# A change to a kernel

A Trainium2 kernel in Tile for eight cores. Each change is traced through the code before it is run; then its result is given, and at the end why.

## The inputs

From the reference program:

~~~python
D_MODEL = 1024
BATCH = 1
SEQ = 256
DEPTH = 1
RET_HEADS = 8
RET_DK = 64
RET_DV = 128
RET_CHUNK = 128
DIFF_HEADS = 8
DIFF_DK = 64
DIFF_DV = 2 * DIFF_DK
Q_BLOCK = 128
EPS = 1e-6
RET_QK = RET_HEADS * RET_DK
RET_V = RET_HEADS * RET_DV
DIFF_QK = DIFF_HEADS * 2 * DIFF_DK
DIFF_V = DIFF_HEADS * DIFF_DV
IN_SPLITS = (RET_QK, RET_QK, RET_V, RET_V, DIFF_QK, DIFF_QK, DIFF_V, DIFF_V, D_MODEL, D_MODEL)
N_IN = 2 * RET_QK + 2 * RET_V + 2 * DIFF_QK + 2 * DIFF_V + 2 * D_MODEL
DEPTH_2 = 2
N_A = DEPTH_2 // 2
N_B = DEPTH_2 - N_A
N_HEADS = 16
HEAD_DIM = D_MODEL // N_HEADS
D_FF = 2816
CONV_WIDTH = 31
RMS_EPS = 1e-6
LN_EPS = 1e-5
HALF_STEP = 0.5
_drawn_inputs = setup_float32
def setup_float32(seed=0):
    out = dict(first_inputs(seed))
    for name, value in second_inputs(seed + 1).items():
        if name != "x":
            out[name + "_2"] = value
    return out
def setup_float32(seed=0):
    import zlib
    import numpy as np
    out = dict(_drawn_inputs(seed))
    spreads = {}
    factors = {'ret_norm_g': 8.0,
     'diff_q_norm_g': 8.0,
     'diff_k_norm_g': 8.0,
     'diff_lq1': 200.0,
     'diff_lk1': 46.352,
     'diff_lq2': 8.0,
     'diff_lk2': 8.0,
     'diff_sub_norm_g': 8.0,
     'ffn1_norm_2': 5.305,
     'mix_norm_2': 4.666,
     'ffn2_norm_2': 6.256,
     'conv_b_pw1_2': 32.222,
     'conv_b_dw_2': 22.959,
     'conv_ln_g_2': 19.764,
     'conv_ln_b_2': 39.9,
     'conv_b_pw2_2': 28.198,
     'kv_norm_2': 18.5,
     'final_norm_2': 25.778}
    for name, (base, spread) in spreads.items():
        noise = np.random.default_rng([zlib.crc32(name.encode()), seed]).standard_normal(out[name].shape)
        drawn = base * np.exp(spread * noise) if base else spread * noise
        out[name] = __import__('jax').numpy.asarray(drawn.astype(out[name].dtype))
    for name, factor in factors.items():
        out[name] = (out[name] * factor).astype(out[name].dtype)
    return out
def setup_inputs():
    return {k: jnp.asarray(v).astype(jnp.bfloat16) for k, v in setup_float32(0).items()}
~~~

## The kernel

This version passes the check below. Parts that the changes do not touch are left out, as marked.

~~~python
import math
import ml_dtypes
import numpy as np
import concourse.bass as bass
from concourse import mybir
ALL = ("core_a", "core_b", "hbm")
BF = mybir.dt.bfloat16
F16 = mybir.dt.float16
F32 = mybir.dt.float32
OP = mybir.AluOpType
AF = mybir.ActivationFunctionType
AX = mybir.AxisListType
GROUPS = [list(range(8))]
def input_shard_spec():
    return {
# ... lines 16 to 26 left out
        "conv_w_dw_2": (None, None, ALL),
        "conv_b_dw_2": (None, ALL),
        "conv_ln_g_2": (None, ALL),
        "conv_ln_b_2": (None, ALL),
        "conv_w_pw2_2": (None, ALL, None),
        "attn_w_q_2": (None, None, ALL),
        "attn_w_o_2": (None, ALL, None),
    }
# ... lines 35 to 45 stand in the diff
        lg = math.log1p(-(2.0 ** (-5.0 - h)))
        d = (p[None, :] - p[:, None]).astype(np.float64)
        rtab[h, :, 0:128] = np.exp((d + 128) * lg) * 0.125
        rtab[h, :, 128:256] = np.where(d >= 0, np.exp(np.maximum(d, 0) * lg), 0.0) * 0.125
        slope = 2.0 ** (-(h + 1))
        e = (p[:, None] - p[None, :]).astype(np.float64)
# ... lines 52 to 61 stand in the diff
    V, S, T, G = nc.vector, nc.scalar, nc.tensor, nc.gpsimd
    consts_np, rtab_np, btab_np = _tables()
    d_const = nc.inline_tensor(consts_np, name="ktab_const")
    d_rtab = nc.inline_tensor(rtab_np, name="ktab_ret")
# ... lines 66 to 71 left out
    ):
        def W(shape, dt, name):
            return wp.tile(shape, dt, name=name)
        ov_next = [0, 0]
        def O(shape, dt, name, late=0):
            size = int(np.prod(shape[1:])) * mybir.dt.size(dt)
            off = ov_next[late]
            ov_next[late] = off + (size + 31) // 32 * 32
            return ov.tile(shape, dt, name=name, offset=off)
        def psA(shape, dt=F32):
            return pp.tile(shape, dt, name="psA", tag="A", bufs=3)
        def psB(shape, dt=F32):
            return pp.tile(shape, dt, name="psB", tag="B", bufs=3)
# ... lines 85 to 121 stand in the diff
                out=tile_ap,
                in_=src[:, bass.ds(pid * mul + off, n)].rearrange("(k p) c -> p k c", p=128),
            )
        w_qk_r = O([128, 8, 128], BF, "w_qk_r")
        w_qkd = O([128, 8, 256], BF, "w_qkd")
        w_v = O([128, 8, 256], BF, "w_v")
        w_gt = O([128, 8, 256], BF, "w_gt")
        w_mg = O([128, 8, 256], BF, "w_mg")
# ... lines 130 to 140 left out
        for t in range(2):
            nc.sync.dma_start(out=xo[16 * t:16 * t + 16, :], in_=ins["x"][0, bass.ds(pid * 16 + 128 * t, 16), :])
        wcols(w_gt[:, :, 0:128], w_in[0], 2048, 128)
        wcols(w_gt[:, :, 128:256], w_in[0], 6144, 128)
        wcols(w_mg[:, :, 0:128], w_in[0], 7168, 128)
        wcols(w_mg[:, :, 128:256], w_in[0], 8192, 128)
        w_ro = O([128, 8, 128], BF, "w_ro")
        w_do = O([128, 8, 128], BF, "w_do")
        nc.sync.dma_start(out=w_ro[:], in_=ins["ret_w_o"][0].rearrange("(k p) c -> p k c", p=128))
# ... lines 150 to 217 stand in the diff
            h = sp.tile(shape, F32, name="rsh" + tag)
            a = sp.tile(shape, F32, name="rsa" + tag)
            V.tensor_scalar(a[:].bitcast(I32), v.bitcast(I32), 1, None, op0=OP.logical_shift_right)
# ... lines 221 to 228 stand in the diff
        for t in range(2):
            V.scalar_tensor_tensor(junk[:], xt[:, t, :], 1.0, xt[:, t, :], op0=OP.mult, op1=OP.mult, accum_out=ss[:, t:t + 1])
        hi = O([128, 8, 256], F16, "hi")
        lo = O([128, 8, 256], F16, "lo")
        for c4 in range(2):
            xp = psA([128, 4, 256], BF)
            for c in range(4):
                for t in range(2):
# ... lines 237 to 244 stand in the diff
        V.tensor_copy(rtok[:], var1[:])
        rsqrt_(rtok[:], [128, 2], "x")
        epsv = W([128, 2], F32, "epsv")
        V.tensor_scalar(epsv[:], var1[:], 64e-6, None, op0=OP.mult)
        dg = W([128, 2, 128], F32, "dg")
        for t in range(2):
            V.tensor_scalar(dg[:, t, :], identb, rtok[:, t:t + 1], None, op0=OP.mult)
        ssb = psC([128, 256])
        T.matmul(ssb[:], lhsT=ones32[:], rhs=dg[:].rearrange("p t c -> p (t c)"), start=True, stop=True)
        rstd1 = W([128, 256], F32, "rstd1")
        V.tensor_copy(rstd1[:], ssb[:])
        xres = [W([128, 8, 16], F32, f"xres{t}") for t in range(2)]
        xop = psC([128, 8, 32], BF)
        for c in range(8):
# ... lines 259 to 267 stand in the diff
            for rhs in rhs_list:
                for c in range(8):
                    T.matmul(ps, lhsT=w[:, c, cols], rhs=rhs[:, c, :], start=(i == 0), stop=(i == n - 1))
                    i += 1
        full = slice(0, 128)
        qkh = W([128, 2, 256], F16, "qkh")
        qkl = W([128, 2, 256], F16, "qkl")
        zqk, rq = [], []
        for t in range(2):
# ... lines 277 to 285 left out
            V.tensor_reduce(rr[:], sq[:], axis=AX.X, op=OP.add)
            V.tensor_scalar(rr[:], rr[:], epsv[:, t:t + 1], None, op0=OP.add)
            rsqrt_(rr[:], [128, 4], "q")
            zn = sp.tile([128, 4, 64], F32, name="zn")
            V.tensor_tensor(zn[:], pz[:].rearrange("p (a b) -> p a b", b=64), rr[:].unsqueeze(2).to_broadcast([128, 4, 64]), op=OP.mult)
            pzt = psB([128, 2, 128])
# ... lines 292 to 298 stand in the diff
        proj(pr[:], w_qk_r, full, [hi])
        qr = W([64, 256], F16, "qr")
        kr = W([64, 256], F16, "kr")
        V.tensor_tensor(qr[:], pr[0:64, :], rstd1[0:64, :], op=OP.mult)
        V.tensor_tensor(kr[:], pr[64:128, :], rstd1[64:128, :], op=OP.mult)
        vv = W([128, 2, 256], F16, "vv")
        for t in range(2):
            pv = psA([128, 256])
            for c in range(8):
# ... lines 308 to 329 stand in the diff
            shared.append(t)
# ... lines 331 to 387 stand in the diff
                for m in range(3):
                    mw = 128 if m < 2 else 96
                    pg = psA([128, 2, 128])
# ... lines 391 to 401 stand in the diff
                pe = sp.tile([128, 2, 256], F16, name="pe")
                sums = sp.tile([128, 2], F32, name="sums")
                nm = sp.tile([128, 2], F32, name="nm")
                for j in range(2):
                    rows = slice(64 * j, 64 * j + 64)
                    s_ = psB([128, 256])
                    T.matmul(s_[:, 0:kw], lhsT=identb, rhs=btab[:, 256 - kw:256], start=True, stop=False)
# ... lines 409 to 420 left out
                pt = psC([128, 2, 128], F16)
# ... lines 422 to 429 left out
                po = psA([128, 2, 128])
                for b in range(t + 1):
                    T.matmul(po[:, 0, :], lhsT=vv[:, b, 0:128], rhs=sc[:, b, :], start=(b == 0), stop=(b == t))
                for b in range(t + 1):
                    T.matmul(po[:, 1, :], lhsT=vv[:, b, 128:256], rhs=aT[:, b, :], start=(b == 0), stop=(b == t))
                o2 = sp.tile([128, 2, 128], BF, name="o2")
                S.activation(o2[:], po[:], AF.Square)
                pn = psC([128, 2, 128])
                T.matmul(pn[:].rearrange("p a b -> p (a b)"), lhsT=onesb[:], rhs=o2[:].rearrange("p a b -> p (a b)"), start=True, stop=True)
# ... lines 439 to 445 stand in the diff
                    V.scalar_tensor_tensor(o16[:, j, :], po[:, j, :], gcol[:, j:j + 1], rn[:, j, :], op0=OP.mult, op1=OP.mult)
                xchg(ago[t], o16[:].rearrange("p a b -> p (a b)"), repeat="R p f -> S p R f")
            def block1b(t):
                q0 = 128 * t
                py = psA([128, 2, 128])
# ... lines 451 to 466 stand in the diff
            wf["ffn2", 1] = load_ffn("ffn2", 1)
            for t in range(2):
                ffn("ffn1", 0, 1, t, agb[0][t], [(R_MIX, agb[1][t])])
            glu = W([128, 286], F16, "glu")
            V.memset(glu[:, 0:30], 0.0)
            def conv(t):
                ag = agb[1][t]
                pg = psA([128, 2, 128])
# ... lines 475 to 484 stand in the diff
                    T.matmul(pc[:], lhsT=diag[:, j, :], rhs=glu[:, 128 * t + j:128 * t + j + 128], start=(j == 0), stop=(j == 30))
# ... lines 486 to 501 stand in the diff
                rsqrt_(ab2[:, 0:1], [128, 1], "l")
                V.scalar_tensor_tensor(ab2[:, 1:2], ms[:, 0:1], -1.0, ab2[:, 0:1], op0=OP.mult, op1=OP.mult)
                dl = sp.tile([128, 2, 128], F32, name="dl")
                for j in range(2):
                    V.tensor_scalar(dl[:, j, :], identb, ab2[:, j:j + 1], None, op0=OP.mult)
                pb = psC([128, 2, 128])
                T.matmul(pb[:].rearrange("p a b -> p (a b)"), lhsT=ones32[:], rhs=dl[:].rearrange("p a b -> p (a b)"), start=True, stop=True)
                dd = sp.tile([128, 128], F32, name="dd")
                V.tensor_tensor(dd[:], pb[:, 0, :], cs[:, 0, :], op=OP.mult)
                V.tensor_tensor(dd[:], pb[:, 1, :], dd[:], op=OP.add)
                ac = sp.tile([128, 128], F16, name="ac")
                S.activation(ac[:], dd[:], AF.Silu, bias=col(R_LNB), scale=col(R_LNG))
                reduce_stage(2, t, [(ac[:], w_p2)], 1.0, [(R_F2, agb[2][t])], bias=True)
            for t in range(2):
# ... lines 516 to 536 stand in the diff
            def attn(t):
                nb = t + 1
                ag = agb[4][t]
                pq_ = psA([128, 128])
# ... lines 541 to 589 stand in the diff
                        out=out[0, 128 * t:128 * t + 128, 128 * c:128 * c + 128].rearrange("(r s) p -> s r p", s=16),
                        in_=ot[16 * c:16 * c + 16, :, :],
                    )
~~~

## The check

Each version is built for the chip and then run in the instruction-level simulator with its race detector on. The run must end, and the outputs must be finite and agree with the reference within bounds. A version can fail by a data race, a semaphore race, a deadlock, NaN or inf, wrong values, a read of memory that it has not written, or a refusal by the build. The simulator fills memory that was never written with NaN and refuses most reads of bytes that still belong to an earlier tile. Tile gives a tile its slot at its first write; tiles of one tag take their slots in the order in which the code first writes them, while other ready work may be reordered; a deadlock over slots is found when the kernel is built.

## Change 1, to the kernel above

~~~diff
--- before.py
+++ after.py
@@ -35,11 +35,10 @@
 def _tables():
     p = np.arange(128)
     ident = np.eye(128)
-    upper = (p[:, None] > p[None, :]).astype(np.float64)
-    maskz = np.where(p[:, None] >= p[None, :], -1e30, 0.0)
+    rev = np.eye(128)[::-1]
+    maskr = np.where(127 - p[None, :] >= p[:, None], -1e30, 0.0)
     sel = (p[:, None] % 16 == np.arange(16)[None, :]).astype(np.float64)
-    blk = (p[:, None] // 64 == p[None, :] // 64).astype(np.float64)
-    consts = np.concatenate([ident, upper, maskz, blk, sel], 1).astype(ml_dtypes.bfloat16)
+    consts = np.concatenate([ident, rev, maskr, sel], 1).astype(ml_dtypes.bfloat16)
     rtab = np.zeros((8, 128, 256), np.float16)
     btab = np.zeros((8, 128, 256), ml_dtypes.bfloat16)
     for h in range(8):
@@ -52,10 +51,11 @@
         btab[h, :, 0:128] = (-slope * (e + 128)).astype(ml_dtypes.bfloat16)
         btab[h, :, 128:256] = np.where(e >= 0, -slope * e, -1e30).astype(ml_dtypes.bfloat16)
     return consts, rtab, btab
-R_NORM, R_F1, R_MIX, R_F2, R_KV, R_FIN, R_BP2 = 0, 8, 24, 40, 56, 64, 72
-R_RET, R_SUB, R_BA, R_BG, R_BDW, R_LNG, R_LNB, R_QG, R_KG, R_LQ, R_LK, R_DW = (
-    80, 81, 82, 83, 84, 85, 86, 87, 88, 89, 90, 91)
-NV = 122
+R_RET, R_SUB, R_QG, R_KG, R_LQ, R_LK = range(6)
+NE = 6
+R_DW, R_F1, R_MIX, R_F2, R_KV, R_FIN, R_BP2, R_BDW, R_LNG, R_LNB, R_BA, R_BG = (
+    0, 31, 47, 63, 79, 87, 95, 103, 104, 105, 106, 107)
+NV = 108
 def kernel(tc, ins, outs):
     nc = tc.nc
     out = outs[0]
@@ -85,37 +85,35 @@
         def psC(shape, dt=F32):
             return pp.tile(shape, dt, name="psC", tag="C", bufs=2)
         pid = nc.sync.partition_id()
+        cst = W([128, 400], BF, "cst")
+        nc.scalar.dma_start(out=cst[:], in_=d_const[:, :])
         xt = O([128, 2, 1024], BF, "xt")
         for t in range(2):
-            nc.sync.dma_start(out=xt[:, t, :], in_=ins["x"][0, 128 * t:128 * t + 128, :])
-        cst = W([128, 528], BF, "cst")
-        nc.sync.dma_start(out=cst[:], in_=d_const[:, :])
-        vec = W([128, 128], BF, "vec")
-        def vrow(r, n, src, eng=nc.scalar):
-            eng.dma_start(out=vec[r:r + n, :], in_=src)
-        V.memset(vec[:], 0.0)
-        vrow(R_NORM, 8, ins["norm_g"][0].rearrange("(k p) -> k p", p=128))
+            nc.scalar.dma_start(out=xt[:, t, :], in_=ins["x"][0, 128 * t:128 * t + 128, :])
+        vecn = W([8, 128], BF, "vecn")
+        nc.scalar.dma_start(out=vecn[:], in_=ins["norm_g"][0].rearrange("(k p) -> k p", p=128))
+        vece = W([NE, 128], BF, "vece")
+        vec = W([NV, 128], BF, "vec")
+        def vrow(tile_, r, n, src, eng=nc.gpsimd, cols=slice(0, 128)):
+            eng.dma_start(out=tile_[r:r + n, cols], in_=src)
         for off in (0, 64):
-            nc.scalar.dma_start(out=vec[R_QG:R_QG + 1, off:off + 64], in_=ins["diff_q_norm_g"][:, :])
-            nc.scalar.dma_start(out=vec[R_KG:R_KG + 1, off:off + 64], in_=ins["diff_k_norm_g"][:, :])
-        nc.scalar.dma_start(out=vec[R_LQ:R_LQ + 1, 0:64], in_=ins["diff_lq1"][:, :])
-        nc.scalar.dma_start(out=vec[R_LQ:R_LQ + 1, 64:128], in_=ins["diff_lq2"][:, :])
-        nc.scalar.dma_start(out=vec[R_LK:R_LK + 1, 0:64], in_=ins["diff_lk1"][:, :])
-        nc.scalar.dma_start(out=vec[R_LK:R_LK + 1, 64:128], in_=ins["diff_lk2"][:, :])
-        vrow(R_RET, 1, ins["ret_norm_g"][:, :])
-        vrow(R_SUB, 1, ins["diff_sub_norm_g"][:, :])
-        vrow(R_F1, 16, ins["ffn1_norm_2"][:, :].rearrange("l (k p) -> (l k) p", p=128))
-        vrow(R_MIX, 16, ins["mix_norm_2"][:, :].rearrange("l (k p) -> (l k) p", p=128))
-        vrow(R_F2, 16, ins["ffn2_norm_2"][:, :].rearrange("l (k p) -> (l k) p", p=128))
-        vrow(R_KV, 8, ins["kv_norm_2"][:].rearrange("(k p) -> k p", p=128))
-        vrow(R_FIN, 8, ins["final_norm_2"][:].rearrange("(k p) -> k p", p=128))
-        vrow(R_BP2, 8, ins["conv_b_pw2_2"][0].rearrange("(k p) -> k p", p=128))
-        vrow(R_BDW, 1, ins["conv_b_dw_2"][:, :])
-        vrow(R_LNG, 1, ins["conv_ln_g_2"][:, :])
-        vrow(R_LNB, 1, ins["conv_ln_b_2"][:, :])
-        vrow(R_DW, 31, ins["conv_w_dw_2"][0])
-        vrow(R_BA, 1, ins["conv_b_pw1_2"][:, bass.ds(pid * 128, 128)], nc.sync)
-        vrow(R_BG, 1, ins["conv_b_pw1_2"][:, bass.ds(pid * 128 + 1024, 128)], nc.sync)
+            c_ = slice(off, off + 64)
+            vrow(vece, R_QG, 1, ins["diff_q_norm_g"][:, :], cols=c_)
+            vrow(vece, R_KG, 1, ins["diff_k_norm_g"][:, :], cols=c_)
+            vrow(vece, R_LQ, 1, ins["diff_lq2" if off else "diff_lq1"][:, :], cols=c_)
+            vrow(vece, R_LK, 1, ins["diff_lk2" if off else "diff_lk1"][:, :], cols=c_)
+        vrow(vece, R_RET, 1, ins["ret_norm_g"][:, :])
+        vrow(vece, R_SUB, 1, ins["diff_sub_norm_g"][:, :])
+        vrow(vec, R_DW, 31, ins["conv_w_dw_2"][0])
+        vrow(vec, R_F1, 16, ins["ffn1_norm_2"][:, :].rearrange("l (k p) -> (l k) p", p=128))
+        vrow(vec, R_MIX, 16, ins["mix_norm_2"][:, :].rearrange("l (k p) -> (l k) p", p=128))
+        vrow(vec, R_F2, 16, ins["ffn2_norm_2"][:, :].rearrange("l (k p) -> (l k) p", p=128))
+        vrow(vec, R_KV, 8, ins["kv_norm_2"][:].rearrange("(k p) -> k p", p=128))
+        vrow(vec, R_FIN, 8, ins["final_norm_2"][:].rearrange("(k p) -> k p", p=128))
+        vrow(vec, R_BP2, 8, ins["conv_b_pw2_2"][0].rearrange("(k p) -> k p", p=128))
+        vrow(vec, R_BDW, 1, ins["conv_b_dw_2"][:, :])
+        vrow(vec, R_LNG, 1, ins["conv_ln_g_2"][:, :])
+        vrow(vec, R_LNB, 1, ins["conv_ln_b_2"][:, :])
         w_in = ins["w_in"]
         def wcols(tile_ap, src, off, n, mul=128):
             nc.sync.dma_start(
@@ -150,68 +148,81 @@
         nc.sync.dma_start(out=w_do[:], in_=ins["diff_w_o"][0].rearrange("(k p) c -> p k c", p=128))
         w_out = W([128, 1024], BF, "w_out")
         nc.sync.dma_start(out=w_out[:], in_=ins["w_out"][0])
-        def load_ffn(nm, i):
+        vrow(vec, R_BA, 1, ins["conv_b_pw1_2"][:, bass.ds(pid * 128, 128)], nc.sync)
+        vrow(vec, R_BG, 1, ins["conv_b_pw1_2"][:, bass.ds(pid * 128 + 1024, 128)], nc.sync)
+        pending = []
+        def later(dst, src):
+            pending.append((dst, src))
+        def release(after=None):
+            if pending:
+                dst, src = pending.pop(0)
+                ld = nc.sync.dma_start(out=dst, in_=src)
+                if after is not None:
+                    tc.add_manual_dep(
+                        ld.ins,
+                        after.ins.name,
+                        mybir.DependencyInfo(mybir.DependencyClass.Sync, mybir.DependencyReason.DATA),
+                        reason="load behind an exchange",
+                    )
+        def load_ffn(nm, i, n0=0):
             mk = (lambda *a: O(*a, late=1)) if i else W
             wg = mk([128, 8, 352], BF, f"wg_{nm}{i}")
             wu = mk([128, 8, 352], BF, f"wu_{nm}{i}")
             wd = mk([128, 3, 1024], BF, f"wd_{nm}{i}")
-            nc.sync.dma_start(out=wg[:], in_=ins[f"{nm}_w_gate_2"][i].rearrange("(k p) c -> p k c", p=128))
-            nc.sync.dma_start(out=wu[:], in_=ins[f"{nm}_w_up_2"][i].rearrange("(k p) c -> p k c", p=128))
-            nc.sync.dma_start(out=wd[:, 0:2, :], in_=ins[f"{nm}_w_down_2"][i, 0:256, :].rearrange("(k p) c -> p k c", p=128))
-            nc.sync.dma_start(out=wd[0:96, 2, :], in_=ins[f"{nm}_w_down_2"][i, 256:352, :])
+            for w_, src in ((wg, ins[f"{nm}_w_gate_2"]), (wu, ins[f"{nm}_w_up_2"])):
+                for k in range(2):
+                    later(w_[:, 4 * k:4 * k + 4, :], src[i, 512 * k:512 * k + 512, :].rearrange("(k p) c -> p k c", p=128))
+            later(wd[:, 0:2, :], ins[f"{nm}_w_down_2"][i, 0:256, :].rearrange("(k p) c -> p k c", p=128))
+            later(wd[0:96, 2, :], ins[f"{nm}_w_down_2"][i, 256:352, :])
+            for _ in range(n0):
+                release()
             return wg, wu, wd
         wf = {}
-        wf["ffn1", 0] = load_ffn("ffn1", 0)
+        wf["ffn1", 0] = load_ffn("ffn1", 0, 4)
+        def latercols(dst, src, off, n):
+            later(dst, src[:, bass.ds(pid * n + off, n)].rearrange("(k p) c -> p k c", p=128))
         w_pa = W([128, 8, 128], BF, "w_pa")
         w_pg = W([128, 8, 128], BF, "w_pg")
-        wcols(w_pa[:], ins["conv_w_pw1_2"][0], 0, 128)
-        wcols(w_pg[:], ins["conv_w_pw1_2"][0], 1024, 128)
+        latercols(w_pa[:], ins["conv_w_pw1_2"][0], 0, 128)
+        latercols(w_pg[:], ins["conv_w_pw1_2"][0], 1024, 128)
         w_p2 = W([128, 1024], BF, "w_p2")
-        nc.sync.dma_start(out=w_p2[:], in_=ins["conv_w_pw2_2"][0])
+        later(w_p2[:], ins["conv_w_pw2_2"][0])
         wf["ffn2", 0] = load_ffn("ffn2", 0)
         w_k = W([128, 8, 128], BF, "w_k")
         w_vv = W([128, 8, 128], BF, "w_vv")
-        wcols(w_k[:], ins["w_kv_2"], 0, 128)
-        wcols(w_vv[:], ins["w_kv_2"], 1024, 128)
+        latercols(w_k[:], ins["w_kv_2"], 0, 128)
+        latercols(w_vv[:], ins["w_kv_2"], 1024, 128)
         w_q = W([128, 8, 128], BF, "w_q")
-        nc.sync.dma_start(out=w_q[:], in_=ins["attn_w_q_2"][0].rearrange("(k p) c -> p k c", p=128))
+        later(w_q[:], ins["attn_w_q_2"][0].rearrange("(k p) c -> p k c", p=128))
         w_ao = W([128, 1024], BF, "w_ao")
-        nc.sync.dma_start(out=w_ao[:], in_=ins["attn_w_o_2"][0])
+        later(w_ao[:], ins["attn_w_o_2"][0])
         identb = cst[:, 0:128]
-        upper = cst[:, 128:256]
-        maskz = cst[:, 256:384]
-        sel = cst[:, 512:528]
+        rev = cst[:, 128:256]
+        maskr = cst[:, 256:384]
+        sel = cst[:, 384:400]
+        nc.scalar.preload_act_table_set("natural_log_exp_and_others")
         ident16 = W([128, 128], F16, "ident16")
+        rev16 = W([128, 128], F16, "rev16")
         ident32 = W([128, 128], F32, "ident32")
         V.tensor_copy(ident32[:], identb)
         V.tensor_copy(ident16[:], identb)
+        V.tensor_copy(rev16[:], rev)
         ones32 = W([128, 128], F32, "ones32")
         onesb = W([128, 128], BF, "onesb")
+        zeros = W([128, 256], F32, "zeros")
         V.memset(ones32[:], 1.0)
         V.memset(onesb[:], 1.0)
-        vps = psC([128, 128], BF)
-        T.transpose(vps[:, 0:NV], vec[0:NV, :], identb[0:NV, 0:NV])
+        V.memset(zeros[:], 0.0)
+        gn = W([128, 8], F32, "gn")
+        vc0 = W([128, NE], F32, "vc0")
         vc = W([128, NV], F32, "vc")
-        V.tensor_copy(vc[:], vps[:, 0:NV])
+        def vcol(dst, src, n):
+            vps = psC([128, 128], BF)
+            T.transpose(vps[:, 0:n], src[0:n, :], identb[0:n, 0:n])
+            V.tensor_copy(dst[:], vps[:, 0:n])
+        vcol(gn, vecn, 8)
         def col(r, n=1):
             return vc[:, r:r + n]
-        nc.scalar.preload_act_table_set("natural_log_exp_and_others")
-        lp = W([128, 4], F32, "lp")
-        V.memset(lp[:], 0.0)
-        V.tensor_mul(lp[0:64, 0:1], vc[0:64, R_LQ:R_LQ + 1], vc[0:64, R_LK:R_LK + 1])
-        V.tensor_mul(lp[64:128, 1:2], vc[64:128, R_LQ:R_LQ + 1], vc[64:128, R_LK:R_LK + 1])
-        lps = psC([128, 2])
-        T.matmul(lps[:], lhsT=ones32[:], rhs=lp[:, 0:2], start=True, stop=True)
-        S.activation(lp[:, 2:4], lps[:], AF.Exp)
-        lam = W([128, 1], F32, "lam")
-        V.scalar_tensor_tensor(lam[:], lp[:, 2:3], 0.2, lp[:, 3:4], op0=OP.add, op1=OP.subtract)
-        g32 = W([128, NV], F32, "g32")
-        V.tensor_scalar(g32[:], vc[:], 32.0, None, op0=OP.mult)
-        gcol = W([128, 8], F32, "gcol")
-        V.tensor_scalar(gcol[:, 0:1], col(R_RET), math.sqrt(128.0), None, op0=OP.mult)
-        V.tensor_scalar(gcol[:, 1:2], col(R_SUB), 0.8 * math.sqrt(128.0), None, op0=OP.mult)
-        V.tensor_scalar(gcol[:, 2:3], col(R_KG), 8.0, None, op0=OP.mult)
-        V.tensor_scalar(gcol[:, 3:4], col(R_BG), 0.5, None, op0=OP.mult)
         I32 = mybir.dt.int32
         def rsqrt_(v, shape, tag):
             y = sp.tile(shape, F32, name="rsy" + tag)
@@ -221,8 +232,11 @@
             V.tensor_scalar(y[:].bitcast(I32), a[:].bitcast(I32), -1.0, float(0x5F3759DF), op0=OP.mult, op1=OP.add)
             V.tensor_scalar(h[:], v, -0.5, None, op0=OP.mult)
             for it in range(2):
-                V.tensor_tensor(a[:], y[:], y[:], op=OP.mult)
-                V.tensor_tensor(a[:], a[:], h[:], op=OP.mult)
+                if shape[1] == 1:
+                    V.scalar_tensor_tensor(a[:], y[:], h[:], y[:], op0=OP.mult, op1=OP.mult)
+                else:
+                    V.tensor_tensor(a[:], y[:], y[:], op=OP.mult)
+                    V.tensor_tensor(a[:], a[:], h[:], op=OP.mult)
                 V.scalar_tensor_tensor(y[:] if it == 0 else v, a[:], 1.5, y[:], op0=OP.add, op1=OP.mult)
         ss = W([128, 2], F32, "ss")
         junk = W([128, 1024], BF, "junk")
@@ -237,8 +251,8 @@
                     T.transpose(xp[:, c, 128 * t:128 * t + 128], xt[:, t, 128 * (4 * c4 + c):128 * (4 * c4 + c) + 128], identb)
             for c in range(4):
                 k = 4 * c4 + c
-                S.activation(hi[:, k, :], xp[:, c, :], AF.Copy, scale=col(R_NORM + k))
-                V.scalar_tensor_tensor(lo[:, k, :], xp[:, c, :], col(R_NORM + k), hi[:, k, :], op0=OP.mult, op1=OP.subtract)
+                S.activation(hi[:, k, :], xp[:, c, :], AF.Copy, scale=gn[:, k:k + 1])
+                V.scalar_tensor_tensor(lo[:, k, :], xp[:, c, :], gn[:, k:k + 1], hi[:, k, :], op0=OP.mult, op1=OP.subtract)
         var1 = W([128, 2], F32, "var1")
         V.tensor_scalar(var1[:], ss[:], 1.0 / 1024, 1e-6, op0=OP.mult, op1=OP.add)
         rtok = W([128, 2], F32, "rtok")
@@ -259,9 +273,20 @@
             T.transpose(xop[:, c, :], xo[:, 128 * c:128 * c + 128], identb[0:32, 0:32])
         for t in range(2):
             V.tensor_copy(xres[t][:], xop[:, :, 16 * t:16 * t + 16])
-        diag = W([128, 31, 128], BF, "diag")
-        for j in range(31):
-            G.tensor_scalar(diag[:, j, :], identb, vc[:, R_DW + j:R_DW + j + 1], 0.5, op0=OP.mult, op1=OP.mult)
+        vcol(vc0, vece, NE)
+        lp = W([128, 4], F32, "lp")
+        V.memset(lp[:], 0.0)
+        V.tensor_mul(lp[0:64, 0:1], vc0[0:64, R_LQ:R_LQ + 1], vc0[0:64, R_LK:R_LK + 1])
+        V.tensor_mul(lp[64:128, 1:2], vc0[64:128, R_LQ:R_LQ + 1], vc0[64:128, R_LK:R_LK + 1])
+        lps = psC([128, 2])
+        T.matmul(lps[:], lhsT=ones32[:], rhs=lp[:, 0:2], start=True, stop=True)
+        S.activation(lp[:, 2:4], lps[:], AF.Exp)
+        lam = W([128, 1], F32, "lam")
+        V.scalar_tensor_tensor(lam[:], lp[:, 2:3], 0.2, lp[:, 3:4], op0=OP.add, op1=OP.subtract)
+        gcol = W([128, 8], F32, "gcol")
+        V.tensor_scalar(gcol[:, 0:1], vc0[:, R_RET:R_RET + 1], math.sqrt(128.0), None, op0=OP.mult)
+        V.tensor_scalar(gcol[:, 1:2], vc0[:, R_SUB:R_SUB + 1], 0.8 * math.sqrt(128.0), None, op0=OP.mult)
+        V.tensor_scalar(gcol[:, 2:3], vc0[:, R_KG:R_KG + 1], 8.0, None, op0=OP.mult)
         def proj(ps, w, cols, rhs_list):
             n = len(rhs_list) * 8
             i = 0
@@ -292,7 +317,7 @@
             for j in range(2):
                 T.transpose(pzt[:, j, :], zn[:, 2 * j:2 * j + 2, :].rearrange("p a b -> p (a b)"), ident32[:])
             cols = slice(128 * t, 128 * t + 128)
-            for j, g_ in enumerate((col(R_QG), gcol[:, 2:3])):
+            for j, g_ in enumerate((vc0[:, R_QG:R_QG + 1], gcol[:, 2:3])):
                 S.activation(qkh[:, j, cols], pzt[:, j, :], AF.Copy, scale=g_)
                 V.scalar_tensor_tensor(qkl[:, j, cols], pzt[:, j, :], g_, qkh[:, j, cols], op0=OP.mult, op1=OP.subtract)
         pr = psA([128, 256])
@@ -308,22 +333,27 @@
                 T.matmul(pv[:], lhsT=hi[:, c, 128 * t:128 * t + 128], rhs=w_v[:, c, :], start=(c == 0), stop=(c == 7))
             S.activation(vv[:, t, :], pv[:], AF.Copy, scale=rtok[:, t:t + 1])
         sg = W([128, 2, 256], F32, "sg")
-        mgz = W([128, 2, 256], F32, "mgz")
-        for j in range(2):
-            pg = psA([128, 256])
-            proj(pg[:], w_gt, slice(128 * j, 128 * j + 128), [hi])
-            gg = sp.tile([128, 256], F32, name="gg")
-            V.tensor_tensor(gg[:], pg[:], rstd1[:], op=OP.mult)
-            tg = sp.tile([128, 256], F32, name="tg")
-            V.tensor_scalar(tg[:], gg[:], -80.0, None, op0=OP.max)
-            S.activation(tg[:], tg[:], AF.Exp, scale=-1.0)
-            S.activation(tg[:], tg[:], AF.Ln, bias=1.0)
-            S.activation(tg[:], tg[:], AF.Exp, scale=-1.0)
-            V.tensor_tensor(sg[:, j, :], tg[:], gg[:], op=OP.mult)
-        for j in range(2):
-            pg = psA([128, 256])
-            proj(pg[:], w_mg, slice(128 * j, 128 * j + 128), [hi])
-            V.tensor_tensor(mgz[:, j, :], pg[:], rstd1[:], op=OP.mult)
+        mgs = W([128, 2, 256], F32, "mgs")
+        for w_, dst in ((w_gt, sg), (w_mg, mgs)):
+            for j in range(2):
+                pg = psA([128, 256])
+                proj(pg[:], w_, slice(128 * j, 128 * j + 128), [hi])
+                gg = sp.tile([128, 256], F32, name="gg")
+                V.tensor_tensor(gg[:], pg[:], rstd1[:], op=OP.mult)
+                tg = sp.tile([128, 256], F32, name="tg")
+                V.tensor_scalar(tg[:], gg[:], -80.0, None, op0=OP.max)
+                S.activation(tg[:], tg[:], AF.Exp, scale=-1.0)
+                S.activation(tg[:], tg[:], AF.Ln, bias=1.0)
+                if dst is sg:
+                    S.activation(tg[:], tg[:], AF.Exp, scale=-1.0)
+                    V.tensor_tensor(sg[:, j, :], tg[:], gg[:], op=OP.mult)
+                else:
+                    S.activation(mgs[:, j, :], tg[:], AF.Exp, scale=-1.0)
+        vcol(vc, vec, NV)
+        V.tensor_scalar(gcol[:, 3:4], col(R_BG), 0.5, None, op0=OP.mult)
+        diag = W([128, 31, 128], BF, "diag")
+        for j in range(31):
+            G.tensor_scalar(diag[:, j, :], identb, vc[:, R_DW + j:R_DW + j + 1], 0.5, op0=OP.mult, op1=OP.mult)
         shared = []
         def X(shape, dt, name):
             t = W(shape, dt, name)
@@ -331,57 +361,70 @@
             return t
         ago = [X([128, 8, 256], F16, f"ago{t}") for t in range(2)]
         NK = 7
-        rsb2 = [[X([128, 1024], F16, f"rsb{i}_{t}") for t in range(2)] for i in range(2)]
+        rsb2 = [[[X([128, 512], F16, f"rsb{i}_{t}_{h}") for h in range(2)] for t in range(2)] for i in range(2)]
         agb2 = [[X([128, 8, 128], F16, f"agb{i}_{t}") for t in range(2)] for i in range(2)]
+        rst2 = [[X([128, 8, 16], F32, f"rst{i}_{t}") for t in range(2)] for i in range(2)]
         rsb = [rsb2[i % 2] for i in range(NK)]
         agb = [agb2[i % 2] for i in range(NK)]
+        rst = [rst2[i % 2] for i in range(NK)]
         agk = [X([128, 8, 128], F16, f"agk{t}") for t in range(2)]
-        agf = [X([128, 8, 128], BF, f"agf{t}") for t in range(2)]
-        lnb = [X([8, 256], F32, f"lnb{t}") for t in range(2)]
-        nsem = 2 + 2 * NK + 2 * (NK - 1) + 2 + 2 + 2
+        lnb = [X([128, 8, 2], F32, f"lnb{t}") for t in range(2)]
+        nsem = 2 + 4 * 2 * NK + 2 + 2
         with tc.collective(replica_groups=GROUPS, shared_outs=[s[:] for s in shared], sems=nsem) as cc:
             sem_i = [0]
-            def xchg(dst, src, **pat):
+            def xchg(dst, src, loads=1, **pat):
                 s = cc.sems[sem_i[0]]
                 sem_i[0] += 1
                 inc = cc.remote_dma_broadcast_einops(dst[:], src, remote_sem=s, **pat)
+                trig = cc.last_trigger
                 cc.wait_inc(s, inc, acquire=[dst[:]])
-            def reduce_stage(i, t, lhs_list, scale, gains, last=False, bias=False):
-                part = sp.tile([128, 1024], F16, name="part")
+                for _ in range(loads):
+                    release(trig)
+            def reduce_stage(i, t, lhs_list, scale, gains, bias=False):
                 n = len(lhs_list)
+                pds = [psB([128, 512]) for _ in range(2)]
+                for j, (lh, rw) in enumerate(lhs_list):
+                    for hh in range(2):
+                        T.matmul(pds[hh][:], lhsT=lh, rhs=rw[:, 512 * hh:512 * hh + 512], start=(j == 0), stop=(j == n - 1))
                 for hh in range(2):
-                    pd = psB([128, 512])
-                    for j, (lh, rw) in enumerate(lhs_list):
-                        T.matmul(pd[:], lhsT=lh, rhs=rw[:, 512 * hh:512 * hh + 512], start=(j == 0), stop=(j == n - 1))
-                    if hh == 0:
-                        S.activation(part[:, 0:512], pd[:], AF.Copy)
-                    else:
-                        V.tensor_copy(part[:, 512:1024], pd[:])
-                rb = rsb[i][t]
-                xchg(rb, part[:], rearrange="R (S p) f -> S (R p) f")
+                    part = sp.tile([128, 512], F16, name=f"part{hh}")
+                    S.activation(part[:, 0:256], pds[hh][:, 0:256], AF.Copy)
+                    V.tensor_copy(part[:, 256:512], pds[hh][:, 256:512])
+                    xchg(rsb[i][t][hh], part[:], loads=hh, rearrange="R (S p) f -> S (R p) f")
                 if bias:
                     V.tensor_tensor(xres[t][:], xres[t][:], col(R_BP2, 8).unsqueeze(2).to_broadcast([128, 8, 16]), op=OP.add)
-                sm = psC([128, 8, 16])
+                sm = psC([128, 9, 16])
+                s2 = sp.tile([128, 8, 16], BF, name="s2")
+                xgs = [sp.tile([128, 8, 16], F16, name=f"xg{j}") for j in range(len(gains))]
+                def gained(j, hs):
+                    gr = gains[j][0]
+                    n_ = hs.stop - hs.start
+                    V.tensor_tensor(xgs[j][:, hs, :], xres[t][:, hs, :], vc[:, gr + hs.start:gr + hs.stop].unsqueeze(2).to_broadcast([128, n_, 16]), op=OP.mult)
+                for hh in range(2):
+                    hs = slice(4 * hh, 4 * hh + 4)
+                    rb = rsb[i][t][hh]
+                    for c in range(4):
+                        T.matmul(sm[:, 4 * hh + c, :], lhsT=rb[:, 128 * c:128 * c + 128], rhs=sel, start=True, stop=True)
+                    V.scalar_tensor_tensor(xres[t][:, hs, :], sm[:, hs, :], scale, xres[t][:, hs, :], op0=OP.mult, op1=OP.add)
+                    gained(0, hs)
+                    S.activation(s2[:, hs, :], xres[t][:, hs, :], AF.Square)
+                xchg(gains[0][1], xgs[0][:].rearrange("p a b -> p (a b)"), repeat="R p f -> S p R f")
                 for c in range(8):
-                    T.matmul(sm[:, c, :], lhsT=rb[:, 128 * c:128 * c + 128], rhs=sel, start=True, stop=True)
-                V.scalar_tensor_tensor(xres[t][:], sm[:], scale, xres[t][:], op0=OP.mult, op1=OP.add)
-                s2 = sp.tile([128, 8, 16], BF, name="s2")
-                S.activation(s2[:], xres[t][:], AF.Square)
-                st = psC([128, 16])
-                for c in range(8):
-                    T.matmul(st[:], lhsT=onesb[:], rhs=s2[:, c, :], start=(c == 0), stop=(c == 7))
+                    T.matmul(sm[:, 8, :], lhsT=onesb[:], rhs=s2[:, c, :], start=(c == 0), stop=(c == 7))
                 rv = sp.tile([128, 16], F32, name="rv")
-                V.tensor_scalar(rv[:], st[:], 1024e-6, None, op0=OP.add)
+                V.tensor_scalar(rv[:], sm[:, 8, :], 1.0 / 1024, 1e-6, op0=OP.mult, op1=OP.add)
                 rsqrt_(rv[:], [128, 16], "k")
-                for gr, dst in gains:
-                    xg = sp.tile([128, 8, 16], F32, name="xg")
-                    V.tensor_tensor(xg[:], xres[t][:], g32[:, gr:gr + 8].unsqueeze(2).to_broadcast([128, 8, 16]), op=OP.mult)
-                    xn = sp.tile([128, 8, 16], BF if last else F16, name="xnl" if last else "xn")
-                    V.tensor_tensor(xn[:], xg[:], rv[:].unsqueeze(1).to_broadcast([128, 8, 16]), op=OP.mult)
-                    xchg(dst, xn[:].rearrange("p a b -> p (a b)"), repeat="R p f -> S p R f")
+                xchg(rst[i][t], rv[:], repeat="R p f -> S p R f")
+                for j in range(1, len(gains)):
+                    gained(j, slice(0, 8))
+                    xchg(gains[j][1], xgs[j][:].rearrange("p a b -> p (a b)"), repeat="R p f -> S p R f")
             def chunk(ag, c):
                 return ag[:, :, 16 * c:16 * c + 16]
-            def ffn(nm, li, i, t, ag, gains, last=False):
+            def rstd(i, t):
+                return rst[i][t][:].rearrange("p a b -> p (a b)")
+            def rstd2(i, t, p=128):
+                return rst[i][t][0:p].rearrange("p a b -> p (a b)").unsqueeze(1).to_broadcast([p, 2, 128])
+            def ffn(nm, li, i, t, ag, gains):
                 wg, wu, wd = wf[nm, li]
                 hid = sp.tile([128, 3, 128], F16, name="hid")
                 lhs = []
@@ -391,11 +434,14 @@
                     for j, w in enumerate((wg, wu)):
                         for c in range(8):
                             T.matmul(pg[0:mw, j, :], lhsT=w[:, c, 128 * m:128 * m + mw], rhs=chunk(ag, c), start=(c == 0), stop=(c == 7))
+                    gu = sp.tile([128, 2, 128], F32, name="gu")
+                    V.tensor_tensor(gu[0:mw], pg[0:mw], rstd2(i - 1, t, mw), op=OP.mult)
                     sl = sp.tile([128, 128], F32, name="sl")
-                    S.activation(sl[0:mw, :], pg[0:mw, 0, :], AF.Silu)
-                    V.tensor_tensor(hid[0:mw, m, :], sl[0:mw, :], pg[0:mw, 1, :], op=OP.mult)
+                    S.activation(sl[0:mw, :], gu[0:mw, 0, :], AF.Silu)
+                    V.tensor_tensor(hid[0:mw, m, :], sl[0:mw, :], gu[0:mw, 1, :], op=OP.mult)
                     lhs.append((hid[0:mw, m, :], wd[0:mw, m, :]))
-                reduce_stage(i, t, lhs, 0.5, gains, last)
+                reduce_stage(i, t, lhs, 0.5, gains)
+            last_exp = []
             def block1(t):
                 kw = 128 * (t + 1)
                 q0 = 128 * t
@@ -439,7 +485,7 @@
                 rn = sp.tile([128, 2, 128], F32, name="rn")
                 V.tensor_scalar(rn[:], pn[:], 128e-6, None, op0=OP.add)
                 S.activation(rn[:], rn[:], AF.Ln)
-                S.activation(rn[:], rn[:], AF.Exp, scale=-0.5)
+                last_exp.append(S.activation(rn[:], rn[:], AF.Exp, scale=-0.5))
                 V.tensor_tensor(rn[:], rn[:], sg[:, :, q0:q0 + 128], op=OP.mult)
                 o16 = sp.tile([128, 2, 128], F16, name="o16")
                 for j in range(2):
@@ -451,16 +497,21 @@
                 for j, w in enumerate((w_ro, w_do)):
                     for c in range(8):
                         T.matmul(py[:, j, :], lhsT=w[:, c, :], rhs=ago[t][:, c, 128 * j:128 * j + 128], start=(c == 0), stop=(c == 7))
-                tm = sp.tile([128, 2, 128], F32, name="tm")
-                nc.scalar.preload_act_table_set("silu_and_others")
-                S.activation(tm[:], mgz[:, :, q0:q0 + 128], AF.Tanh, scale=0.5)
                 mm = sp.tile([128, 2, 128], F32, name="mm")
-                V.scalar_tensor_tensor(mm[:], tm[:], 1.0, py[:], op0=OP.add, op1=OP.mult)
+                V.tensor_tensor(mm[:], py[:], mgs[:, :, q0:q0 + 128], op=OP.mult)
                 m16 = sp.tile([128, 128], F16, name="m16")
                 V.tensor_tensor(m16[:], mm[:, 0, :], mm[:, 1, :], op=OP.add)
-                reduce_stage(0, t, [(m16[:], w_out)], 0.5, [(R_F1, agb[0][t])])
+                reduce_stage(0, t, [(m16[:], w_out)], 1.0, [(R_F1, agb[0][t])])
             for t in range(2):
                 block1(t)
+            ld = nc.scalar.preload_act_table_set("silu_and_others")
+            for e_ in last_exp:
+                tc.add_manual_dep(
+                    ld.ins,
+                    e_.ins.name,
+                    mybir.DependencyInfo(mybir.DependencyClass.Sync, mybir.DependencyReason.DATA),
+                    reason="table set after the last exp",
+                )
             for t in range(2):
                 block1b(t)
             wf["ffn1", 1] = load_ffn("ffn1", 1)
@@ -475,10 +526,12 @@
                 for j, w in enumerate((w_pa, w_pg)):
                     for c in range(8):
                         T.matmul(pg[:, j, :], lhsT=w[:, c, :], rhs=chunk(ag, c), start=(c == 0), stop=(c == 7))
+                gb = sp.tile([128, 2, 128], F32, name="gu")
+                V.tensor_tensor(gb[:], pg[:], rstd2(1, t), op=OP.mult)
                 th = sp.tile([128, 128], F32, name="th")
-                S.activation(th[:], pg[:, 1, :], AF.Tanh, bias=gcol[:, 3:4], scale=0.5)
+                S.activation(th[:], gb[:, 1, :], AF.Tanh, bias=gcol[:, 3:4], scale=0.5)
                 ab = sp.tile([128, 128], F32, name="ab")
-                V.tensor_scalar(ab[:], pg[:, 0, :], col(R_BA), None, op0=OP.add)
+                V.tensor_scalar(ab[:], gb[:, 0, :], col(R_BA), None, op0=OP.add)
                 V.scalar_tensor_tensor(glu[:, 30 + 128 * t:158 + 128 * t], th[:], 1.0, ab[:], op0=OP.add, op1=OP.mult)
                 pc = psA([128, 128])
                 for j in range(31):
@@ -486,16 +539,15 @@
                 cs = sp.tile([128, 2, 128], F32, name="cs")
                 V.tensor_scalar(cs[:, 0, :], pc[:], col(R_BDW), None, op0=OP.add)
                 S.activation(cs[:, 1, :], cs[:, 0, :], AF.Square)
-                pst = psC([1, 256])
-                T.matmul(pst[:], lhsT=ones32[:, 0:1], rhs=cs[:].rearrange("p a b -> p (a b)"), start=True, stop=True)
-                row = sp.tile([1, 256], F32, name="row")
+                pst = psC([128, 2])
+                for j in range(2):
+                    T.matmul(pst[:, j:j + 1], lhsT=cs[:, j, :], rhs=ones32[:, 0:1], start=True, stop=True)
+                row = sp.tile([128, 2], F32, name="row")
                 V.tensor_copy(row[:], pst[:])
-                xchg(lnb[t], row[:], repeat="R p f -> S (R p) f")
-                pl = psC([128, 2])
-                for j in range(2):
-                    T.matmul(pl[:, j:j + 1], lhsT=lnb[t][:, 128 * j:128 * j + 128], rhs=ones32[0:8, 0:1], start=True, stop=True)
+                xchg(lnb[t], row[:], repeat="R p f -> S p R f")
                 ms = sp.tile([128, 2], F32, name="ms")
-                V.tensor_scalar(ms[:], pl[:], 1.0 / 1024, None, op0=OP.mult)
+                V.tensor_reduce(ms[:], lnb[t][:].rearrange("p r j -> p j r"), axis=AX.X, op=OP.add)
+                V.tensor_scalar(ms[:], ms[:], 1.0 / 1024, None, op0=OP.mult)
                 ab2 = sp.tile([128, 2], F32, name="ab2")
                 V.tensor_tensor(ab2[:, 1:2], ms[:, 0:1], ms[:, 0:1], op=OP.mult)
                 V.scalar_tensor_tensor(ab2[:, 0:1], ms[:, 1:2], 1e-5, ab2[:, 1:2], op0=OP.add, op1=OP.subtract)
@@ -516,21 +568,26 @@
                 conv(t)
             for t in range(2):
                 ffn("ffn2", 0, 3, t, agb[2][t], [(R_F1 + 8, agb[3][t]), (R_KV, agk[t])])
-            k16 = W([128, 256], F16, "k16")
-            v16 = W([128, 2, 128], F16, "v16")
+            krev = W([128, 2, 128], F16, "krev")
+            vrev = W([128, 2, 128], F16, "vrev")
             def kvproj(t):
                 ag = agk[t]
                 pk = psA([128, 2, 128])
-                for c in range(8):
-                    T.matmul(pk[:, 0, :], lhsT=w_k[:, c, :], rhs=chunk(ag, c), start=(c == 0), stop=(c == 7))
-                for c in range(8):
-                    T.matmul(pk[:, 1, :], lhsT=w_vv[:, c, :], rhs=chunk(ag, c), start=(c == 0), stop=(c == 7))
-                V.tensor_copy(k16[:, 128 * t:128 * t + 128], pk[:, 0, :])
-                vt = sp.tile([128, 128], F16, name="vt")
-                S.activation(vt[:], pk[:, 1, :], AF.Copy)
-                pvt = psC([128, 128], F16)
-                T.transpose(pvt[:], vt[:], ident16[:])
-                V.tensor_copy(v16[:, t, :], pvt[:])
+                for j, w in enumerate((w_k, w_vv)):
+                    for c in range(8):
+                        T.matmul(pk[:, j, :], lhsT=w[:, c, :], rhs=chunk(ag, c), start=(c == 0), stop=(c == 7))
+                kv = sp.tile([128, 2, 128], F16, name="kv")
+                V.tensor_tensor(kv[:], pk[:], rstd2(3, t), op=OP.mult)
+                pt = psC([128, 2, 128], F16)
+                for j in range(2):
+                    T.transpose(pt[:, j, :], kv[:, j, :], ident16[:])
+                kvt = sp.tile([128, 2, 128], F16, name="kvt")
+                V.tensor_copy(kvt[:], pt[:])
+                pr = psC([128, 2, 128])
+                T.matmul(pr[:, 0, :], lhsT=kvt[:, 0, :], rhs=rev16[:], start=True, stop=True)
+                T.matmul(pr[:, 1, :], lhsT=rev16[:], rhs=kvt[:, 1, :], start=True, stop=True)
+                S.activation(krev[:, t, :], pr[:, 0, :], AF.Copy)
+                S.activation(vrev[:, t, :], pr[:, 1, :], AF.Copy)
             for t in range(2):
                 ffn("ffn1", 1, 4, t, agb[3][t], [(R_MIX + 8, agb[4][t])])
                 kvproj(t)
@@ -541,49 +598,53 @@
                 for c in range(8):
                     T.matmul(pq_[:], lhsT=w_q[:, c, :], rhs=chunk(ag, c), start=(c == 0), stop=(c == 7))
                 q16 = sp.tile([128, 128], F16, name="q16")
-                V.tensor_scalar(q16[:], pq_[:], 0.125, None, op0=OP.mult)
-                nc.scalar.preload_act_table_set("natural_log_exp_and_others")
+                V.scalar_tensor_tensor(q16[:], pq_[:], 0.125, rstd(4, t), op0=OP.mult, op1=OP.mult)
+                nk = 128 * nb
+                z = psB([128, 2, nk])
+                for h in range(2):
+                    rows = slice(64 * h, 64 * h + 64)
+                    for b in range(nb):
+                        T.matmul(z[:, h, 128 * b:128 * b + 128], lhsT=q16[rows, :], rhs=krev[rows, t - b, :], start=True, stop=(b > 0))
+                        if b == 0:
+                            T.matmul(z[:, h, 0:128], lhsT=identb, rhs=maskr, start=False, stop=True)
+                th = sp.tile([128, 2, 256], F32, name="zth")
+                cp = sp.tile([128, 2, 257], F32, name="zcp")
+                wt = sp.tile([128, 2, 256], F16, name="zwt")
+                V.memset(cp[:, :, 0:1], 1.0)
+                S.activation(th[:, :, 0:nk], z[:], AF.Tanh, scale=0.5)
+                pw = psA([128, 2, 2, 128], F16)
+                wT = sp.tile([128, 2, 2, 128], F16, name="zwT")
+                for h in range(2):
+                    V.tensor_scalar(th[:, h, 0:nk], th[:, h, 0:nk], -0.5, 0.5, op0=OP.mult, op1=OP.add)
+                    V.tensor_tensor_scan(cp[:, h, 1:nk + 1], th[:, h, 0:nk], zeros[:, 0:nk], 1.0, op0=OP.mult, op1=OP.add)
+                    V.tensor_tensor(wt[:, h, 0:nk], cp[:, h, 0:nk], cp[:, h, 1:nk + 1], op=OP.subtract)
+                    for b in range(nb):
+                        T.transpose(pw[:, h, b, :], wt[:, h, 128 * b:128 * b + 128], ident16[:])
+                    S.activation(wT[:, h, 0:nb, :], pw[:, h, 0:nb, :], AF.Copy)
                 po = psC([128, 128])
                 for h in range(2):
                     rows = slice(64 * h, 64 * h + 64)
-                    z = psB([128, 2, 128])
                     for b in range(nb):
-                        T.matmul(z[:, b, :], lhsT=k16[rows, 128 * b:128 * b + 128], rhs=q16[rows, :], start=True, stop=(b < t))
-                        if b == t:
-                            T.matmul(z[:, b, :], lhsT=identb, rhs=maskz, start=False, stop=True)
-                    zz = z[:, 0:nb, :]
-                    e = sp.tile([128, 2, 128], F32, name="e")
-                    S.activation(e[:, 0:nb, :], zz, AF.Abs)
-                    S.activation(e[:, 0:nb, :], e[:, 0:nb, :], AF.Exp, scale=-1.0)
-                    S.activation(e[:, 0:nb, :], e[:, 0:nb, :], AF.Ln, bias=1.0)
-                    lb = sp.tile([128, 2, 128], F32, name="lb")
-                    V.scalar_tensor_tensor(lb[:, 0:nb, :], zz, 0.0, e[:, 0:nb, :], op0=OP.min, op1=OP.subtract)
-                    lm = sp.tile([128, 2, 128], F16, name="lm")
-                    V.tensor_tensor(lm[:, 0:nb, :], lb[:, 0:nb, :], zz, op=OP.subtract)
-                    lr = psB([128, 2, 128])
-                    for b in range(nb):
-                        T.matmul(lr[:, b, :], lhsT=upper, rhs=lm[:, b, :], start=True, stop=(b == t))
-                        if b < t:
-                            T.matmul(lr[:, b, :], lhsT=onesb[:], rhs=lm[:, t, :], start=False, stop=True)
-                    V.tensor_tensor(lb[:, 0:nb, :], lr[:, 0:nb, :], lb[:, 0:nb, :], op=OP.add)
-                    wt = sp.tile([128, 2, 128], F16, name="wt")
-                    S.activation(wt[:, 0:nb, :], lb[:, 0:nb, :], AF.Exp)
-                    for b in range(nb):
-                        T.matmul(po[rows, :], lhsT=v16[:, b, rows], rhs=wt[:, b, :], start=(b == 0), stop=(b == t))
+                        T.matmul(po[rows, :], lhsT=vrev[:, t - b, rows], rhs=wT[:, h, b, :], start=(b == 0), stop=(b == t))
                 ao = sp.tile([128, 128], F16, name="ao")
                 V.tensor_copy(ao[:], po[:])
                 reduce_stage(5, t, [(ao[:], w_ao)], 1.0, [(R_F2 + 8, agb[5][t])])
             for t in range(2):
                 attn(t)
             for t in range(2):
-                ffn("ffn2", 1, 6, t, agb[5][t], [(R_FIN, agf[t])], last=True)
-            for t in range(2):
+                ffn("ffn2", 1, 6, t, agb[5][t], [(R_FIN, agb[6][t])])
+            for t in range(2):
+                rt = sp.tile([128, 8, 16], F32, name="rt")
+                V.tensor_tensor(rt[:], rst[6][t][:], sel.unsqueeze(1).to_broadcast([128, 8, 16]), op=OP.mult)
+                rf = sp.tile([128, 8], F32, name="rf")
+                V.tensor_reduce(rf[:], rt[:], axis=AX.X, op=OP.add)
                 ot = sp.tile([128, 8, 128], BF, name="ot")
-                pt = psA([128, 8, 128], BF)
+                pt = psA([128, 8, 128], F16)
                 for r in range(8):
-                    T.transpose(pt[:, r, :], agf[t][:, r, :], identb)
-                S.activation(ot[:, 0:4, :], pt[:, 0:4, :], AF.Copy)
-                V.tensor_copy(ot[:, 4:8, :], pt[:, 4:8, :])
+                    T.transpose(pt[:, r, :], agb[6][t][:, r, :], ident16[:])
+                for r in range(3):
+                    S.activation(ot[:, r, :], pt[:, r, :], AF.Copy, scale=rf[:, r:r + 1])
+                V.tensor_tensor(ot[:, 3:8, :], pt[:, 3:8, :], rf[:, 3:8].unsqueeze(2).to_broadcast([128, 5, 128]), op=OP.mult)
                 for c in range(8):
                     eng = nc.sync if c % 2 == 0 else nc.scalar
                     eng.dma_start(
~~~

### Trace

1. Hunks in order.
 - Constants: `cst` becomes [128,400] (ident, rev, maskr, sel).
 - Vectors: split into `vecn`, `vece` and `vec`, with no memset.
 - Weight loads: queued in `pending` and released by exchanges.
 - Setup: `vcol`, `gn`, `vc0` and `zeros` appear, and `rsqrt_` gets a one-column form.
 - Merge gates: `mgz` becomes `mgs`; `diag` moves later.
 - Exchange buffers: `rsb` is split in halves, `rst` is new, `lnb` is reshaped, `agf` goes, and `nsem` changes.
 - `reduce_stage`: sends unnormalised F16 and `rv` separately; `sm` has nine columns groups in one tag C bank.
 - Then ffn, table preload, conv, kvproj with reversed tokens, attn with a scan and one `z` for both heads, and the final output.

2. Unwritten rows? `vec`: 0–30 DW, 31–46, 47–62, 63–78, 79–86, 87–94, 95–102, then 103 to 107 one row each, the last two by `nc.sync`. That is 108 = NV. `vece`: six rows, four of them in two 64-column halves. All bytes that the transposes read are written.

3. Early readers of `vc`? The q/k loop uses `vc0[:, R_QG:R_QG + 1]` and `gcol[:, 2:3]`, written after `vcol(vc0, vece, NE)`. The `hi`/`lo` loop uses `gn`. `gcol[:, 3:4]` and `diag` follow `vcol(vc, vec, NV)`. Each write precedes its read.

4. Does every weight get released before its first reader? After `load_ffn("ffn1", 0, 4)` two wd pieces remain; then come w_pa, w_pg, w_p2, six ffn2 pieces, w_k, w_vv, w_q, w_ao: 15 pending.
 - Two `ago` exchanges release both wd pieces.
 - block1b(0) makes three releases (hh=1, gain, rst): w_pa, w_pg, w_p2. block1b(1): three ffn2 pieces.
 - Twelve late pieces join. Stage 1 releases the other three ffn2 pieces, then w_k, w_vv, w_q.
 - conv(0) has four: w_ao and three of ffn1 layer 1. conv(1) has four: the other three and one of ffn2 layer 1.
 - Stage 3 at t=0 has four, and t=1 takes the last one.
 Every load is coded before its reader.

5. Semaphores: `2 + 4 * 2 * NK + 2 + 2` = 62. Uses: 2 `ago`, 14 stage calls times 4 (two halves, gain, rst) = 56, 2 `agk`, 2 `lnb` = 62. Each exchange takes its own.

6. Can a peer overwrite `rst[3]` with `rst[5]` before kvproj has read it? A peer sends rst[5][t] after receiving every core's rsb[5][t]. Each core sends that after attn(t), which reads `krev[rows, t - b, :]`, including block t, produced after `V.tensor_tensor(kv[:], pk[:], rstd2(3, t)...)`. The order follows. For rsb[i+2], the peer needs agb[i+1] from every core, and that gain depends on xres already updated through the matmuls reading rsb[i]. Causality covers both.

7. Could the ninth group of `sm` lose its partial sum? Groups 0–7 are single matmuls with start and stop. The group at `sm[:, 8, :]` is coded after them, starts once and adds seven times; no later start occurs in that bank before c=7. The same-tensor bank order keeps it behind the second half's matmuls.

8. Numbers: `rv` is now rsqrt of ss/1024 + 1e-6, matching the former factor 32. `mgs` is the sigmoid, so scale 0.5 with tanh+1 becomes 1.0. `rf` picks token p%16 of core r by `sel`, which fits the transposed partition 16c+s.

9. Reversal: `krev[f, j]` = K[f, 127-j] and `vrev[j, f]` = V[127-j, f]. `maskr` masks 127-j >= p, so key >= query, as `maskz` did. tanh gives -1 there, hence factor 1. The scan's cp[j] - cp[j+1] is sigmoid times the product over later keys; blocks run t, t-1. The formula holds. Masked values do not give NaN.

10. PSUM writes in attn. `z = psB([128, 2, nk])`: for t=1, nk=256, so 2·256·4 = 2048 B, exactly one bank. The loop writes both heads into it, with `rows = slice(64 * h, 64 * h + 64)` for both operands. Issue order for t=1:
 - h=0, b=0: operands on partitions 0–63, columns 0–127 of head 0.
 - mask: `lhsT=identb`, all 128 rows.
 - h=0, b=1: partitions 0–63, `z[:, 0, 128:256]`.
 - h=1, b=0: partitions 64–127, `z[:, 1, 0:128]`.
 - mask, then h=1, b=1.
 The third and fourth are neighbours on TensorE. Their row tiles differ (0 and 64), and each writes 128 output partitions, so all four quadrants of one bank.

11. Does something order those two? No PSUM read or other engine stands between them; q16 and krev are already ready. On queue order, the Trainium skill's TensorE page says that matmuls in different row groups run concurrently, starting about 4 ns apart. Its PSUM page says different row tiles may not access one bank at once, that software must keep them apart, and that such writes raise a collision at four or more columns; here there are 128. Tile gives these two TensorE instructions queue order only, which is not enough across row tiles. Disjoint columns do not help, since the conflict is by bank and quadrant.

12. Was it present before? The removed code took `z = psB([128, 2, 128])` inside the head loop, so each head had its own bank; block1's `s_` is likewise allocated inside its j loop. The separation was lost with the merged `z`. At t=0 the full-height mask stands between the heads, so t=1 is the plain case.

13. Remaining: `pw` is 1024 B and the last `pt` 2048 B in F16, each one bank, with matching transpose dtypes. `po[rows, :]` uses column halves with all 128 contraction rows, so no row tile differs there. Scan operands share a start partition. The bodies of the exchange and preload calls are not printed.

14. Weighing: only the merged `z` leaves accesses unordered; numbers, loads, semaphores and exchange reuse close. The forecast is a PSUM bank conflict between the two heads' score matmuls at attn(1). The uncertainty is whether the race detector covers two TensorE row tiles.

Verdict before the run: it fails with a data race (chance of passing: 42 in 100).

### Result

The version failed with a data race.

~~~text
concourse.bass_interp.WorkerRaceCondition: Worker process crashed during simulation: 1 (exit code 1), 3 (exit code 1), 4 (exit code 1), 5 (exit code 1), 7 (exit code 1), 8 (exit code 1)
Worker 1 raised bass_rust.PsumBankConflict: PSUM bank conflict (core 0): PE WRITE(psB_1991) and the earlier PE WRITE(psB_1991) both use PSUM bank 7, partitions 0-31, and nothing orders them: the earlier instruction is PE instruction #1596 and engine PE is only synchronized with PE instructions through #1594. PSUM collision: two Tensor Engine matmuls from different row tiles (stationary operands at SBUF partitions 0 and 64, tiling mode 64x128) write the same PSUM bank quadrant (partitions 0-127 and 0-127) without ordering. The PE array runs different row tiles of one tiling mode concurrently; o [cut]
Prior Instruction I-1992 :  PE Matmult out=[dt.float32@psB_1991_set:[[256, 128], [1, 128]]] in=[dt.float16@krev_1664_set:[[256, 64], [1, 128]], dt.float16@q16_1989_set:[[128, 64], [1, 128]]] start_tensor_calc=True stop_tensor_calc=False tile_size=(64, 128) tile_position=(0, 0) ldweights=False  layer=timed_kernel
Current Instruction I-1994 :  PE Matmult out=[dt.float32@psB_1991_set+128:[[256, 128], [1, 128]]] in=[dt.float16@krev_1664_set+16384:[[256, 64], [1, 128]], dt.float16@q16_1989_set+8192:[[128, 64], [1, 128]]] start_tensor_calc=True stop_tensor_calc=False tile_size=(64, 128) tile_position=(64, 0) ldweights=False  layer=timed_kernel
Prior Instruction Traceback:
File "kernel.py", line 633, in kernel
attn(t)
File "kernel.py", line 607, in attn
T.matmul(z[:, h, 128 * b:128 * b + 128], lhsT=q16[rows, :], rhs=krev[rows, t - b, :], start=True, stop=(b > 0))
~~~

## Trying a fix

Steps 10 to 12 found this merged `z`. I-1992 and I-1994 are its two heads' first score matmuls, stationary partitions 0 and 64. The row stride of 256 puts them at t=0, so the checker did not take the mask between them as order. Each head needs its own bank, as `s_` has.

~~~diff
--- before.py
+++ after.py
@@ -601,16 +601,17 @@
                 V.scalar_tensor_tensor(q16[:], pq_[:], 0.125, rstd(4, t), op0=OP.mult, op1=OP.mult)
                 nk = 128 * nb
-                z = psB([128, 2, nk])
+                z = [psB([128, nk]) for _ in range(2)]
                 for h in range(2):
                     rows = slice(64 * h, 64 * h + 64)
                     for b in range(nb):
-                        T.matmul(z[:, h, 128 * b:128 * b + 128], lhsT=q16[rows, :], rhs=krev[rows, t - b, :], start=True, stop=(b > 0))
+                        T.matmul(z[h][:, 128 * b:128 * b + 128], lhsT=q16[rows, :], rhs=krev[rows, t - b, :], start=True, stop=(b > 0))
                         if b == 0:
-                            T.matmul(z[:, h, 0:128], lhsT=identb, rhs=maskr, start=False, stop=True)
+                            T.matmul(z[h][:, 0:128], lhsT=identb, rhs=maskr, start=False, stop=True)
                 th = sp.tile([128, 2, 256], F32, name="zth")
                 cp = sp.tile([128, 2, 257], F32, name="zcp")
                 wt = sp.tile([128, 2, 256], F16, name="zwt")
                 V.memset(cp[:, :, 0:1], 1.0)
-                S.activation(th[:, :, 0:nk], z[:], AF.Tanh, scale=0.5)
+                for h in range(2):
+                    S.activation(th[:, h, 0:nk], z[h][:], AF.Tanh, scale=0.5)
                 pw = psA([128, 2, 2, 128], F16)
                 wT = sp.tile([128, 2, 2, 128], F16, name="zwT")
~~~

Two live tiles never share a bank, so matmuls from the row tiles at 0 and 64 no longer meet in one. Tag B has three slots; a pair of `z` tiles takes two, and each is free after its tanh, so no slot deadlock is expected. PSUM stays at eight banks. The scan, the last two stages and the output comparison may still hide a fault, since the run stopped before them; the traced arithmetic makes that the smaller risk. Chance of passing: 82 in 100.

The patched version passed the check.

The pass confirms the cause: with one bank per head, the two row tiles no longer meet, and the scan, the last two stages and the outputs also held (the patched version was not run on a chip). The patch cures the fault and adds no order between the heads. It gives up the single tanh over both heads and one tag B bank. No other printed place needs mending; `s_` is already allocated per head.

## Why change 1 failed

The rule is on the Trainium skill's PSUM page: different row tiles may not write one bank quadrant at once, disjoint columns do not help, and software must order them. Under Tile, two TensorE instructions on one tile, with no other engine's access between them, get only queue order. Before the change, `z = psB([128, 2, 128])` inside the head loop kept the heads in separate banks.

A chip would be harmed: at t=1, head 0's b=1 and head 1's b=0 are adjacent, and the page gives error 1004 as measured at four or more columns. At t=0 the full-height mask stands between the two; the run shows only that the checker does not take it as order.

The trace in hindsight. Steps 10 and 11 decided it: one bank, row tiles 0 and 64, queue order only. Step 12 misleads where it implies that t=0 is safer in the check: the full-height mask does stand between the heads, but the checker reports the pair at t=0. Step 14 inherits this: it names only attn(1), but both calls hold such a pair and the checker stopped at `attn(0)`. The recounts hold: 15 pending loads, 62 semaphores, 2048 B for `z` at t=1. The closing doubt, whether the detector covers two row tiles, is settled: it does. Step 13 left the exchange and preload bodies unread.

To carry over. When per-head PSUM tiles are merged into one, check whether the heads' matmuls take operands from different start partitions; if so they are different row tiles, and in one tiling mode they need separate banks or quadrants, or an order that software makes between them. Queue order is not enough, and in this run the checker did not take a full-height matmul coded between them as order.
